# A change to a kernel

A Trainium2 kernel in Tile. Each change is traced through the code before it is run; then its result is given, and at the end why.

## The inputs

From the reference program:

~~~python
D_MODEL = 1024
BATCH = 1
SEQ = 256
DEPTH = 1
GRID_W = 64
CTX_LEN = 256
D_MIX = D_MODEL
D_FOURIER = D_MIX // 4
FOURIER_GROUPS = 4
D_FG = D_FOURIER // FOURIER_GROUPS
HEAD_DIM = 64
NA_HEADS = (D_MIX // 2) // HEAD_DIM
D_NA = NA_HEADS * HEAD_DIM
D_CONV = D_MIX - D_FOURIER - D_NA
CONV_WIDTH = 3
D_IN_PROJ = D_FOURIER + 3 * D_NA + 3 * D_CONV
NA_KH = 8
NA_KW = 16
NA_QB = 16
NA_KB = 32
N_GROUPS = 4
EXPERTS_PER_GROUP = 8
N_EXPERTS = N_GROUPS * EXPERTS_PER_GROUP
TOP_K = 2
D_EXPERT = 512
EPS = 1e-6
NEG_INF = -1e30
kernel_name = "hybrid_fourier_natten_shortconv_hmoe_dit"
_drawn_inputs = setup_inputs
def setup_inputs(seed: int = 0) -> dict:
    key = jax.random.key(seed)
    ks = jax.random.split(key, 24)
    d = D_MODEL
    nrm = lambda k, shape, s: jax.random.normal(k, shape, jnp.float32) * s
    return {
        "x": nrm(ks[0], (BATCH, SEQ, d), 1.0),
        "c": nrm(ks[1], (BATCH, d), 1.0),
        "ctx": nrm(ks[2], (BATCH, CTX_LEN, d), 1.0),
        "c_ctx": nrm(ks[3], (d,), 1.0),
        "w_ada": nrm(ks[4], (DEPTH, d, 6 * d), 0.5 * d ** -0.5),
        "b_ada": nrm(ks[5], (DEPTH, 6 * d), 0.02),
        "norm1": 1.0 + nrm(ks[6], (DEPTH, d), 0.05),
        "norm2": 1.0 + nrm(ks[7], (DEPTH, d), 0.05),
        "w_in": nrm(ks[8], (DEPTH, d, D_IN_PROJ), d ** -0.5),
        "w_fourier": nrm(ks[9], (DEPTH, D_FOURIER, D_FOURIER), D_FOURIER ** -0.5),
        "w_conv": nrm(ks[10], (DEPTH, CONV_WIDTH, D_CONV), CONV_WIDTH ** -0.5),
        "rpb": nrm(ks[11], (DEPTH, NA_HEADS, 2 * NA_KH - 1, 2 * NA_KW - 1), 0.1),
        "w_out": nrm(ks[12], (DEPTH, D_MIX, d), D_MIX ** -0.5),
        "w_rg": nrm(ks[13], (DEPTH, d, N_GROUPS), d ** -0.5),
        "b_rg": nrm(ks[14], (DEPTH, N_GROUPS), 0.01),
        "w_re": nrm(ks[15], (DEPTH, d, N_EXPERTS), d ** -0.5),
        "b_re": nrm(ks[16], (DEPTH, N_EXPERTS), 0.01),
        "w_gate": nrm(ks[17], (DEPTH, N_EXPERTS, d, D_EXPERT), d ** -0.5),
        "w_up": nrm(ks[18], (DEPTH, N_EXPERTS, d, D_EXPERT), d ** -0.5),
        "w_down": nrm(ks[19], (DEPTH, N_EXPERTS, D_EXPERT, d), D_EXPERT ** -0.5),
        "norm_final": 1.0 + nrm(ks[20], (d,), 0.05),
    }
def setup_inputs(seed=0):
    import zlib
    import numpy as np
    out = dict(_drawn_inputs(seed))
    spreads = {}
    factors = {'norm2': 2.891, 'rpb': 8.0, 'b_rg': 8.0, 'b_re': 5.854}
    for name, (base, spread) in spreads.items():
        noise = np.random.default_rng([zlib.crc32(name.encode()), seed]).standard_normal(out[name].shape)
        drawn = base * np.exp(spread * noise) if base else spread * noise
        out[name] = __import__('jax').numpy.asarray(drawn.astype(out[name].dtype))
    for name, factor in factors.items():
        out[name] = (out[name] * factor).astype(out[name].dtype)
    return out
~~~

## The kernel

This version passes the check below. Parts that the changes do not touch are left out, as marked.

~~~python
import math
from contextlib import ExitStack
import numpy as np
import concourse.bass as bass
import concourse.tile as tile
from concourse import mybir
from concourse.masks import make_identity
from concourse._compat import with_exitstack
F32 = mybir.dt.float32
F32R = mybir.dt.float32r
BF16 = mybir.dt.bfloat16
I32 = mybir.dt.int32
U32 = mybir.dt.uint32
AF = mybir.ActivationFunctionType
OP = mybir.AluOpType
AX = mybir.AxisListType
PSUM = bass.MemoryType.PSUM
P = 128
D = 1024
SEQ = 256
NJ = D // P
HEADS = 8
DH = 64
GW = 64
ROWS = SEQ // GW
# ... lines 26 to 31 left out
NEG = -1e30
# ... lines 33 to 36 left out
CA = {}
_n = 0
for _name, _w in (("c", 8), ("cc", 8), ("n1", 8), ("b1", 16), ("mask", 64), ("g8", 128), ("rp", 56),
                  ("n2", 8), ("b2", 16), ("nf", 8), ("conv", 6), ("br", 40), ("wr", 320)):
    CA[_name] = slice(_n, _n + _w)
    _n += _w
CA_W = _n
CB = {}
_n = 0
for _name, _w in (("dft", 512), ("bd", 256), ("wf", 512)):
    CB[_name] = slice(_n, _n + _w)
    _n += _w
CB_W = _n
@with_exitstack
def tile_kernel(ctx: ExitStack, tc: tile.TileContext, x, cx, small_a, small_b, b_g1, b_g2, w_ada, w_in, w_out, w_gu, w_dn, out):
    nc = tc.nc
    PE, DVE, ACT, POOL, SP = nc.tensor, nc.vector, nc.scalar, nc.gpsimd, nc.sync
    ctx.enter_context(tc.manual_schedule())
    keep = ctx.enter_context(tc.tile_pool(name="keep", bufs=1, side="left"))
    slabs = ctx.enter_context(tc.tile_pool(name="slabs", bufs=1, side="left"))
    pro = ctx.enter_context(ExitStack())
    pp = pro.enter_context(tc.tile_pool(name="pre", bufs=1, side="right"))
    ps = pro.enter_context(tc.tile_pool(name="ps", bufs=1, space=PSUM))
    def bank(shape=(P, 512)):
        return ps.tile(list(shape), F32, name="b", tag="b", bufs=8)
    def blk(i, n=P):
        return slice(i * n, (i + 1) * n)
    live = set()
    more = []
    def take(name, dt=F32):
        if more and more[-1] is None:
            more[-1] = name
            return more[0].tile([P, 4096], dt, name=name, tag="slab", bufs=1)
        assert len(live) < NSLAB, sorted(live)
        live.add(name)
        return slabs.tile([P, 4096], dt, name=name, tag="slab", bufs=NSLAB)
    def hold(name, dt=F32):
        t = take(name, dt)
        POOL.tensor_copy(t[:, 0:1], zero)
        return t
    queue = []
# ... lines 78 to 85 stand in the diff
    queue.reverse()
    loaded = {}
    spare = [0]
    def pump():
        while queue:
# ... lines 91 to 97 stand in the diff
            queue.pop()
            if kind == "ctx":
                for t in range(2):
                    SP.dma_start(cs[:, t, :], src[blk(t), :])
            elif piece:
# ... lines 103 to 109 stand in the diff
                    SP.dma_start(v[0][:, q, :, a:b], v[1][:, q, :, a:b])
            elif kind == "gu1" and i == NE - 1:
                v = [w.rearrange("p (s j f) -> p s j f", s=2, j=4) for w in (loaded[kind, i], src)]
                for j in range(4):
                    SP.dma_start(v[0][:, :, j, :], v[1][:, :, j, :])
            else:
                SP.dma_start(loaded[kind, i], src)
    def drop(*names):
        for n in names:
            if more and more[-1] == n:
                more[-1] = None
            else:
                live.remove(n)
    xs = keep.tile([P, 2, D], F32, name="xs")
    sa = keep.tile([P, CA_W], F32, name="sa")
    rg = sa[:, 0:256]
    SP.dma_start(sa, small_a)
    for t in range(2):
        SP.dma_start(xs[:, t, :], x[blk(t), :])
    slab_c = take("c")
    cs = slab_c[:, 0:2048].rearrange("p (t f) -> p t f", t=2)
# ... lines 131 to 139 stand in the diff
    r1 = ct.rearrange("p m n -> p (m n)")
    bq = slab_g[:, 3332:3844]
    for q in range(2):
        ACT.dma_start(bq[32 * q:32 * q + 1, :], b_g1[q:q + 1])
    slab_a = take("a")
    bt = slab_a[:, 0:3072].rearrange("p (h r c) -> p h r c", h=HEADS, r=6)
    qt = slab_a[:, 3072:4096].rearrange("p (m n) -> p m n", m=4)
    rq = [slab_a[:, 3072 + 128 * i:3200 + 128 * i] for i in range(2)]
    ut = take("u").rearrange("p (j n) -> p j n", j=NJ)
    uhl = [take("uh", F32R).rearrange("p (j n) -> p j n", j=NJ), take("ul", F32R).rearrange("p (j n) -> p j n", j=NJ)]
    acc = pp.tile([P, 2048], F32, name="acc")
    pump()
    ident = keep.tile([P, P], F32, name="ident")
    make_identity(nc, ident)
    ones = keep.tile([P, P], F32, name="ones")
    DVE.memset(ones, 1.0)
    onesb = keep.tile([P, P], BF16, name="onesb")
    DVE.memset(onesb, 1.0)
    cst = keep.tile([P, 8], F32, name="cst")
    eps, zero, rr, most = cst[:, 0:1], cst[:, 1:2], cst[:, 2:4], cst[:, 4:5]
    DVE.memset(eps, EPS)
    DVE.memset(zero, 0.0)
    DVE.memset(sct, 0.0)
    io_i = acc[:, 0:P].bitcast(I32)
    POOL.iota(io_i, pattern=[[1, P]], base=0, channel_multiplier=-1)
    iota_e = keep.tile([P, NE], F32, name="iota_e")
    POOL.iota(iota_e, pattern=[[1, NE]], base=0, channel_multiplier=0, allow_small_or_imprecise_dtypes=True)
    iota_r = keep.tile([P, CAP], F32, name="iota_r")
    POOL.tensor_scalar(iota_r, iota_e[:, 0:CAP], -OFF, None, op0=OP.add)
    trib = keep.tile([P, P], BF16, name="trib")
    POOL.tensor_scalar(trib, io_i, 0.0, None, op0=OP.is_gt)
    def inv_rms(dst, ss):
        ACT.activation(dst, ss, AF.Sqrt, bias=eps, scale=1.0 / D)
        DVE.reciprocal(dst, dst)
    def normalise(src):
        for s in range(2):
            st = pp.tile([P, 2], F32, name="st", bufs=2)
            ACT.activation(xnb[s], src[:, s, :], AF.Square, accum_out=st[:, 0:1])
            inv_rms(st[:, 1:2], st[:, 0:1])
            DVE.tensor_scalar(xnb[s], src[:, s, :], st[:, 1:2], None, op0=OP.mult)
    def transposed(n0):
        for s in range(2):
            for h in range(2):
                pt = bank((P, 4, P))
                for j in range(4):
                    PE.transpose(pt[:, j, :], xnb[s][:, blk(4 * h + j)], ident)
                (ACT.copy if h else DVE.tensor_copy)(ut[:, 4 * h:4 * h + 4, n0 + s * P:n0 + (s + 1) * P], pt)
    ACT.activation(sct[:, :, 0], sa[:, CA["c"]], AF.Silu)
    ACT.activation(sct[:, :, 1], sa[:, CA["cc"]], AF.Silu)
    scx = keep.tile([P, NJ], F32, name="scx")
    DVE.tensor_copy(scx, sct[:, :, 0])
    normalise(xs)
    transposed(0)
    g8 = slab_a[0:96, 3328:3392].bitcast(BF16)
    DVE.tensor_copy(g8, sa[0:96, CA["g8"]])
    rp = sa[0:96, CA["rp"]]
    rpb3 = slab_a[0:96, 3392:3420].bitcast(BF16)
    rh = slab_a[0:96, 3420:3448].bitcast(BF16)
    rt = slab_a[0:96, 3448:3504]
    DVE.tensor_copy(rpb3[0:32], rp[0:32])
    for i in (1, 2):
        s = slice(32 * i, 32 * i + 32)
        DVE.tensor_copy(rh[s], rp[s])
        DVE.tensor_tensor(rt[s], rp[s], rh[s], OP.subtract)
        if i == 1:
            DVE.tensor_copy(rpb3[s], rt[s])
        else:
            DVE.tensor_copy(rh[s], rt[s])
            DVE.tensor_tensor(rpb3[s], rt[s], rh[s], OP.subtract)
    def band(g):
        pb = bank((64, 8, 64))
        for i in range(8):
            ck = 8 * g + i
# ... lines 213 to 223 stand in the diff
            for q in range(4):
                PE.matmul(pa[blk(q, 32), 0:128], sct[:, j, :], w[:, j, blk(q)], start=(j == 0), stop=(j == NJ - 1))
        drop(f"ada0_{t}")
    def columns(r, n, pick):
        pt = bank((P, n // P, P))
        for cb in range(n // P):
# ... lines 230 to 239 stand in the diff
    def first_rows(c):
        pa = bank()
        ada_pe(c, pa)
        pump()
        ACT.copy(rq[c % 2], pa[:, 0:128])
    def first_columns(c):
        js = blk(c, 2)
        columns(rq[c % 2], 128, lambda v: DVE.tensor_tensor(m1[:, :, :, js], v[:, 0:2, :, 0].rearrange("p s (k c) -> p s k c", k=2),
                                                               b1[:, None, :, js].to_broadcast([P, 2, 2, 2]), OP.add))
        n1 = sa[:, CA["n1"]][:, js]
        DVE.scalar_tensor_tensor(a1[:, :, js], a1[:, :, js], 1.0, n1[:, None, :].to_broadcast([P, 2, 2]), op0=OP.add, op1=OP.mult)
    def modulate(s, *js):
        n = slice(s * SEQ, (s + 1) * SEQ)
        for j in js:
            u = ut[:, j, n]
            DVE.tensor_scalar(u, u, a1[:, s, j:j + 1], sh1[:, s, j:j + 1], op0=OP.mult, op1=OP.add)
            ACT.copy(uhl[0][:, j, n], u)
        for j in js:
            DVE.tensor_tensor(uhl[1][:, j, n], ut[:, j, n], uhl[0][:, j, n].bitcast(F32), OP.subtract)
    pieces = [("ada1", t, 2 * t + jj, h) for t in range(4) for jj in range(2) for h in range(2)]
    pieces += [("ada2", t, 4 * (t % 2) + jj, 0) for t in range(3) for jj in range(4)]
    def sums(n):
        for _ in range(n):
            kind, t, j, h = pieces.pop(0)
            k = 2 if kind == "ada1" else 4
            w = loaded[kind, t].rearrange("p (j f) -> p j f", j=k)[:, j % k, blk(h, D)]
            a = acc[:, blk(h, D)] if kind == "ada1" else acc2
            if j == 0:
                DVE.tensor_scalar(a, w, scx[:, j:j + 1], None, op0=OP.mult)
            else:
                DVE.scalar_tensor_tensor(a, w, scx[:, j:j + 1], a, op0=OP.mult, op1=OP.add)
            if j % k == k - 1 and (h == 1 or kind == "ada2"):
                drop(f"{kind}_{t}")
# ... lines 273 to 283 stand in the diff
    split = {}
    def ahead(n):
        while len(split) <= min(n, len(chunks) - 1):
            kind, i, c = chunks[len(split)]
            src = loaded[kind, i][:, blk(c, 1024)]
            ws = pp.tile([P, 2, 1024], F32R, name="ws", tag="ws", bufs=3)
            ACT.copy(ws[:, 0], src)
            DVE.tensor_tensor(ws[:, 1], src, ws[:, 0].bitcast(F32), OP.subtract)
            split[kind, i, c] = ws
            if c == 3:
                drop(f"{kind}_{i}")
                pump()
    def project(i, c, outs, mid=None):
        ahead(min(chunks.index(("in", i, c)) + 1, 19))
        ws = split["in", i, c].rearrange("p s (j f) -> p s j f", j=2)
        for jj in range(2):
            j = 2 * c + jj
            for parts in outs:
                for m, (po, cols, toks, wst) in enumerate(parts):
                    for n, (a, b) in enumerate(TERMS):
                        wv, uv = ws[:, a if wst else b, jj, cols], uhl[b if wst else a][:, j, toks]
                        PE.matmul(po, wv if wst else uv, uv if wst else wv, start=(j == 0 and m == 0 and n == 0),
                                  stop=(j == NJ - 1 and m == len(parts) - 1 and n == 2))
            if mid and jj == 0:
                mid()
    XT, ALL = slice(0, SEQ), slice(0, 512)
    ahead(0)
    first_rows(0)
    first_columns(0)
    modulate(0, 0, 1)
    normalise(cs)
    pf, pg = bank((P, 2, SEQ)), bank((P, 2, SEQ))
    fgb = [[(pf[:, t, :], XT, blk(t), False) for t in range(2)], [(pg[:, m, :], blk(2 + m), XT, True) for m in range(2)]]
    pk = [bank() for m in range(4)]
    keys = [[(pk[m], blk(m), ALL, True)] for m in range(4)]
    for c in range(4):
        project(0, c, fgb)
        if c == 0:
            transposed(SEQ)
            drop("c")
            pump()
        modulate(1, 2 * c, 2 * c + 1)
        if c < 3:
            first_rows(c + 1)
        def mid():
            first_columns(c + 1)
            modulate(0, 2 * c + 2, 2 * c + 3)
            band(2 * c)
            band(2 * c + 1)
        def last():
            band(6)
            band(7)
        if c == 3:
            drop("u")
            DVE.tensor_copy(ft, pf)
            ACT.copy(gbt, pg)
            slab_kv = hold("kv")
            spare[0] = 0
            pump()
        if c == 1:
            spare[0] = 1
        project(1, c, keys, mid if c < 3 else last)
    def mixed(j, src):
        ACT.copy(cat[:, 0, j, :], src)
        DVE.tensor_tensor(cat[:, 1, j, :], src, cat[:, 0, j, :].bitcast(F32), OP.subtract)
    kt = slab_kv[:, 0:2048].rearrange("p (m n) -> p m n", m=4)
# ... lines 350 to 423 stand in the diff
            for hh in range(2):
                h = 2 * m + hh
# ... lines 426 to 435 stand in the diff
        first, last = i == 20, i == 27
        ws = split["out", n // 4, n % 4].rearrange("p s (h f) -> p s h f", h=2)
        for t in ts:
            for h in range(2):
                if first:
# ... lines 441 to 540 stand in the diff
    ACT.activation(rr, zero.to_broadcast([P, 2]), AF.Sqrt)
    lg = keep.tile([P, 2, 8 + NE], F32, name="lg")
    gl, le = lg[:, :, 0:8], lg[:, :, 8:]
    ss = keep.tile([P, 4], F32, name="ss")
    junk = pp.tile([P, 2, D], F32, name="junk", tag="ws", bufs=3)
    mg = keep.tile([P, 2, 8], F32, name="mg")
    ig = keep.tile([P, 2, 8], U32, name="ig")
    sm = keep.tile([P, 2, 16], F32, name="sm")
    ng = keep.tile([P, 2, NG], F32, name="ng")
    me = keep.tile([P, 2, 8], F32, name="me")
    ie = keep.tile([P, 2, 8], U32, name="ie")
    oh = keep.tile([P, 2, 2, NE], F32, name="oh")
    msk = keep.tile([P, 2, NE], BF16, name="msk")
    cmb = keep.tile([P, 2, NE], F32, name="cmb")
    rk = keep.tile([P, 2, NE], F32, name="rk")
# ... lines 556 to 562 stand in the diff
            (DVE.tensor_copy if h else ACT.copy)(x1t[:, 4 * h:4 * h + 4, blk(t)], pt)
        for h in range(2):
            ACT.activation(junk[:, t, blk(h, 512)], xs[:, t, blk(h, 512)], AF.Square, accum_out=ss[:, 2 * t + h:2 * t + h + 1])
        DVE.tensor_tensor(rr[:, t:t + 1], ss[:, 2 * t:2 * t + 1], ss[:, 2 * t + 1:2 * t + 2], OP.add)
        inv_rms(rr[:, t:t + 1], rr[:, t:t + 1])
    pls = {}
    def logits(t):
        pl = pls[t] = bank((P, 40))
        for j in range(NJ):
            PE.matmul(pl, x1t[:, j, blk(t)], wr[:, j, :], start=(j == 0), stop=(j == NJ - 1))
    def route(t):
        lv = le[:, t, :].rearrange("p (g e) -> p g e", g=NG)
        return [lambda: DVE.scalar_tensor_tensor(lg[:, t, :], pls[t], rr[:, t:t + 1], lb, op0=OP.mult, op1=OP.add),
                lambda: DVE.max(mg[:, t, :], gl[:, t, :]),
                lambda: DVE.max_index(ig[:, t, :], mg[:, t, :], gl[:, t, :]),
                lambda: DVE.tensor_tensor(ng[:, t, :], iota_e[:, 0:NG], ig[:, t, 0:1].to_broadcast([P, NG]), OP.not_equal),
                lambda: DVE.scalar_tensor_tensor(lv, ng[:, t, :, None].to_broadcast([P, NG, EPG]), NEG, lv, op0=OP.mult, op1=OP.add),
                lambda: DVE.max(me[:, t, :], le[:, t, :]),
                lambda: DVE.max_index(ie[:, t, :], me[:, t, :], le[:, t, :]),
                lambda: DVE.tensor_tensor(oh[:, t], iota_e[:, None, :].to_broadcast([P, 2, NE]), ie[:, t, 0:2, None].to_broadcast([P, 2, NE]), OP.is_equal),
                lambda: DVE.tensor_tensor(msk[:, t, :], oh[:, t, 0, :], oh[:, t, 1, :], OP.add)]
    drop("kv", "f")
    pump()
    mix(6, (0,))
    mix(7, (0,))
    mix(5, (1,))
    x1(0)
    mix(6, (1,))
    logits(0)
    mix(7, (1,))
    drop("cat")
    pump()
    r0, r1 = route(0), route(1)
    for f in r0[:4]:
        f()
    x1(1)
    for f in r0[4:]:
        f()
    logits(1)
    def onehot(g, st, *ts):
        for t in ts or (slice(0, 2),):
            r = rk[:, t, 4 * g:4 * g + 4]
            n = list(st[:, t].shape)
            DVE.tensor_tensor(st[:, t], r[..., None].to_broadcast(n), iota_r[:, None, :].to_broadcast(n) if len(n) == 3 else
                              iota_r[:, None, None, :].to_broadcast(n), OP.is_equal)
        return st
    fsr = keep.tile([P, 2, 4, CAP], F32, name="fsr")
    def place(t, p):
        return [lambda: DVE.scalar_tensor_tensor(rk[:, t, :], msk[:, t, :], -OFF, p, op0=OP.mult, op1=OP.add),
                lambda: onehot(0, fsr, t),
                lambda: DVE.tensor_scalar(fsr[:, t], fsr[:, t], rr[:, t:t + 1], None, op0=OP.mult)]
    pr = [bank((P, NE)) for _ in range(3)]
    PE.matmul(pr[0], trib, msk[:, 0, :], start=True, stop=True)
    p0 = place(0, pr[0])
    for i, f in enumerate(r1):
# ... lines 618 to 625 left out
    DVE.tensor_reduce(most, pr[2], axis=AX.X, op=OP.max)
    over = keep.tile([P, 1], I32, name="over")
    DVE.tensor_scalar(over, most, float(CAP), None, op0=OP.is_gt)
    ge = keep.tile([P, 2, NG], F32, name="ge")
    for t in range(2):
        DVE.tensor_scalar(sm[:, t, 1:2], mg[:, t, 0:1], -1.0, None, op0=OP.mult)
        ACT.activation(ge[:, t, :], gl[:, t, 0:4], AF.Exp, bias=sm[:, t, 1:2], scale=1.0, accum_out=sm[:, t, 2:3])
    DVE.tensor_tensor(sm[:, :, 6:7], me[:, :, 1:2], me[:, :, 0:1], OP.subtract)
    ACT.activation(sm[:, :, 7:8], sm[:, :, 6:7], AF.Exp)
    DVE.tensor_scalar(sm[:, :, 8:9], sm[:, :, 7:8], 1.0, None, op0=OP.add)
    DVE.tensor_tensor(sm[:, :, 8:9], sm[:, :, 8:9], sm[:, :, 2:3], OP.mult)
    DVE.reciprocal(sm[:, :, 10:11], sm[:, :, 8:9])
    DVE.tensor_tensor(sm[:, :, 11:12], sm[:, :, 10:11], sm[:, :, 7:8], OP.mult)
    DVE.tensor_tensor(oh, oh, sm[:, :, 10:12, None].to_broadcast([P, 2, 2, NE]), OP.mult)
    DVE.tensor_tensor(cmb, oh[:, :, 0, :], oh[:, :, 1, :], OP.add)
    pro.close()
    more += [ctx.enter_context(tc.tile_pool(name="more", bufs=1, side="right")), None]
    pump()
    mo = ctx.enter_context(tc.tile_pool(name="mo", bufs=1, side="right", reuse_waits="tile"))
    pm = ctx.enter_context(tc.tile_pool(name="pm", bufs=1, space=PSUM))
    def mbank(shape=(P, 512), tag="b"):
        return pm.tile(list(shape), F32, name="m", tag=tag, bufs={"b": 7, "f": 1}[tag])
# ... lines 648 to 650 left out
    def group(g):
# ... lines 652 to 654 left out
        if g:
            DVE.tensor_tensor(sr, st, rr[:, :, None, None].to_broadcast([P, 2, 4, CAP]), OP.mult)
        xg = mo.tile([P, NJ, P], F32, name="xg", tag="xg")
        for h in range(2):
            pg = mbank((P, 4, P))
            for j in range(4):
                jj = 4 * h + j
                for t in range(2):
                    PE.matmul(pg[:, j, :], xs[:, t, jj * P:(jj + 1) * P], sr[:, t], start=(t == 0), stop=(t == 1))
            for j in range(4):
                jj = 4 * h + j
                if j % 2:
                    ACT.activation(xg[:, jj, :], pg[:, j, :], AF.Identity, bias=sh2[:, 0, jj:jj + 1], scale=a2[:, 0, jj:jj + 1])
                else:
                    DVE.tensor_scalar(xg[:, jj, :], pg[:, j, :], a2[:, 0, jj:jj + 1], sh2[:, 0, jj:jj + 1], op0=OP.mult, op1=OP.add)
        sw = mo.tile([P, 2, 4, CAP], F32, name="sw", tag="sw")
        POOL.tensor_tensor(sw, st, cmb[:, :, 4 * g:4 * g + 4, None].to_broadcast([P, 2, 4, CAP]), OP.mult)
        pg = mbank((P, 2, P))
        for t in range(2):
            PE.transpose(pg[:, t, :], sw[:, t], ident)
        sl = mo.tile([P, 2, P], F32, name="sl", tag="sl")
        ACT.copy(sl, pg)
        yg = mo.tile([P, D], F32, name="yg", tag="yg")
# ... lines 678 to 683 left out
    def hidden(e, fill={}, work=None):
        g, i = divmod(e, 4)
        xg = state[g][0]
        wgu = [loaded[f"gu{h}", e].rearrange("p (s j f) -> p s j f", s=2, j=4) for h in range(2)]
        pg = mbank((P, 2, P))
        for j in range(NJ):
            for q in range(4):
                PE.matmul(pg[32 * q:32 * q + 32], xg[:, j, CAP * i:CAP * (i + 1)], wgu[j // 4][:, :, j % 4, q * P:(q + 1) * P],
                          start=(j == 0), stop=(j == NJ - 1))
            if j % 4 == 3:
                drop(f"gu{j // 4}_{e}")
                pump()
            for k in fill.get(j, ()):
                work(k)
        sg = mo.tile([P, P], F32, name="sg", tag="sg", bufs=2)
        ACT.activation(sg, pg[:, 0, :], AF.Silu)
        hh = mo.tile([P, P], F32, name="hh", bufs=2)
        DVE.tensor_tensor(hh, pg[:, 1, :], sg, OP.mult)
        pt = mbank((P, P))
        PE.transpose(pt, hh, ident)
        ht = mo.tile([P, P], F32, name="ht", bufs=2)
        DVE.tensor_copy(ht, pt)
        return ht
    def project_down(e, ht, yg, i):
        wdn = loaded["dn", e].rearrange("p (q k f) -> p q k f", q=4, k=4)
# ... lines 709 to 712 left out
        drop(f"dn_{e}")
        pump()
        for q in range(4):
            dst, src = yg[32 * i:32 * i + 32, blk(q, 256)], pd[32 * q:32 * q + 32, :]
            if e >= NE - 4:
                DVE.tensor_tensor(dst, src, g2b[32 * i:32 * i + 32, blk(q, 256)], OP.mult)
            else:
                (ACT.copy if q % 2 else DVE.tensor_copy)(dst, src)
# ... lines 721 to 724 left out
    def gain_rows():
        for h in range(2):
            pb = mbank((P, 4, P))
            for j in range(4):
                PE.matmul(pb[:, j, :], sa[:, CA["nf"]][:, 4 * h + j:4 * h + j + 1].to_broadcast([P, P]), ident, start=True, stop=True)
            ACT.copy(nfb[:, blk(h, 512)], pb)
    def gate_rows():
        for q in range(4):
            pb = mbank((P, 256))
            PE.matmul(pb, ones[32 * q:32 * q + 1, :], rg[32 * q:32 * q + 1, :], start=True, stop=True)
            ACT.copy(g2b[:, blk(q, 256)], pb)
    def overflow():
        late = mo.tile([P, 2, NE], F32, name="late")
        DVE.scalar_tensor_tensor(late, rk, CAP - OFF - 0.5, cmb, op0=OP.is_gt, op1=OP.mult)
        for t in range(2):
            xt = mo.tile([P, D], F32, name="xt", tag="yg")
            DVE.tensor_scalar(xt, xs[:, t, :], rr[:, t:t + 1], None, op0=OP.mult)
            xf = mo.tile([P, NJ, P], F32, name="xf", tag="xg")
            for j in range(NJ):
                pt = mbank((P, P), "f")
                PE.transpose(pt, xt[:, blk(j)], ident)
                DVE.tensor_scalar(xf[:, j, :], pt, a2[:, 0, j:j + 1], sh2[:, 0, j:j + 1], op0=OP.mult, op1=OP.add)
            for e in range(NE):
                gu = w_gu[e].rearrange("h p (s j f) -> p h s j f", s=2, j=4)
                dn = w_dn[e].rearrange("p (q k f) -> p q k f", q=4, k=4)
                for k in range(4):
                    pg = mbank((P, 2, P), "f")
                    for s in range(2):
                        w = mo.tile([P, NJ, P], F32, name="fw", tag="yg")
                        for h in range(2):
                            POOL.dma_start(w[:, 4 * h:4 * h + 4, :], gu[:, h, s, :, blk(k)])
# ... lines 756 to 784 left out
    junk, sl1 = fin[:, 2 * D:2 * D + 512], fin[:, 2 * D + 512:2 * D + 768].rearrange("p (t n) -> p t n", t=2)
# ... lines 786 to 788 left out
    for t in range(2):
        for h in range(2):
            hs = blk(h, 512)
            DVE.tensor_tensor(junk, yp[2 * t + h], g2b[:, hs], OP.mult)
            DVE.tensor_tensor(xs[:, t, hs], xs[:, t, hs], junk, OP.add)
    py = {}
# ... lines 795 to 826 left out
    def add(q, a, b):
# ... lines 828 to 868 left out
def _constants():
    n = np.arange(SEQ)
    th = 2.0 * np.pi * ((n[:, None] * n[None, :]) % SEQ) / SEQ
    dft = np.concatenate([np.cos(th)[:, 0:129], np.sin(th)[:, 1:128]], axis=1).reshape(2, P, 256).transpose(1, 0, 2).reshape(P, 512)
    m = np.arange(64)
    ph = 2.0 * np.pi * ((m[:, None] * m[None, :]) % 64) / 64
    scale = 1.0 / math.sqrt(SEQ * 64)
    bd = np.zeros((P, 2, P))
    for i in range(2):
        s = slice(64 * i, 64 * i + 64)
        bd[s, 0, s] = np.cos(ph) * scale
        bd[s, 1, s] = -np.sin(ph) * scale
# ... lines 881 to 883 left out
    mask = np.tile(np.where(valid, 0.0, NEG), (2, 1))
# ... lines 885 to 892 left out
def kernel(**inputs):
# ... lines 894 to 898 left out
    dft, bd, mask, g8 = _constants()
# ... lines 900 to 902 left out
    a2 = wa[:, 4096:6144].reshape(2, 4, P, 2, 1024).transpose(3, 0, 2, 1, 4).reshape(4, P, 4096)
    w_ada = np.concatenate([a0, a1, a2])
    wi = a["w_in"][0].reshape(NJ, P, 2560).transpose(1, 0, 2)
    groups = [np.r_[0:256, 1792:2048], np.r_[768:1280], np.r_[256:768], np.r_[1280:1792], np.r_[2048:2560]]
    w_in = np.stack([wi[:, :, g].reshape(P, 4096) for g in groups])
# ... lines 908 to 911 left out
    sa = np.zeros((P, CA_W), np.float32)
# ... lines 913 to 943 left out
~~~

## The check

Each version is built for the chip and then run in the instruction-level simulator with its race detector on. The run must end, and the outputs must be finite and agree with the reference within bounds. A version can fail by a data race, a semaphore race, a deadlock, NaN or inf, wrong values, a read of memory that it has not written, or a refusal by the build. The simulator fills memory that was never written with NaN and refuses most reads of bytes that still belong to an earlier tile. Tile gives a tile its slot at its first write; tiles of one tag take their slots in the order in which the code first writes them, while other ready work may be reordered; a deadlock over slots is found when the kernel is built. The race detector takes semaphore waits and drains, with what follows from them, as order. Queue order serves between TensorE's matmuls and transposes, except in the row-tile case below; on another engine it does not order a compute instruction's write after an earlier compute instruction's read, whatever the distance. It also counts as data races, when nothing orders them, two engines on one PSUM bank and 32-partition quadrant, reads included; two matmuls from different row tiles of one tiling mode into one bank and quadrant; and two Pool instructions in which different Q7 cores both read or both write the same 16 partitions, the cores being counted from each operand's start partition. A wait on an engine's compute instruction covers its earlier compute instructions. Most reads of SBUF or PSUM bytes last written under another tensor's name are refused, padding included.

## Change 1, to the kernel above

~~~diff
--- before.py
+++ after.py
@@ -78,8 +78,8 @@
     for c in range(4):
         queue += [("ada0", c, w_ada[c]), ("in", 0, c)] + ([("ctx", 0, cx)] if c == 0 else []) + [("in", 1, c)]
     first = [("ada1", t, w_ada[4 + t]) for t in range(4)]
-    queue += [("in", 3, w_in[3])] + first[0:2] + [("in", 2, w_in[2]), first[2], ("in", 4, w_in[4]), first[3]]
-    queue += [("small", 0, small_b)] + [("ada2", t, w_ada[8 + t]) for t in range(2)]
+    queue += [("in", 3, w_in[3]), ("small", 0, small_b)] + first[0:2] + [("in", 2, w_in[2]), first[2], ("in", 4, w_in[4]), first[3]]
+    queue += [("g2", 0, b_g2)] + [("ada2", t, w_ada[8 + t]) for t in range(2)]
     queue += [("out", 0, w_out[0])] + [("ada2", t, w_ada[8 + t]) for t in range(2, 4)] + [("out", 1, w_out[1])]
     for e in range(NE):
         queue += [("gu0", e, w_gu[e, 0]), ("gu1", e, w_gu[e, 1]), ("dn", e, w_dn[e])]
@@ -91,7 +91,7 @@
             kind, i, src = queue[-1]
             piece = kind == "in" and i < 2
             name = "f" if kind == "small" else f"{kind}_{i}"
-            if not (kind == "ctx" or name in live):
+            if not (kind in ("ctx", "g2") or name in live):
                 if NSLAB - len(live) <= spare[0] and (not more or more[-1]):
                     return
                 loaded[kind, i] = take(name)
@@ -103,7 +103,8 @@
                 SP.dma_start(loaded[kind, i][:, blk(src, 1024)], w_in[i][:, blk(src, 1024)])
             elif kind == "small":
                 SP.dma_start(loaded[kind, i][:, 0:CB_W], src)
-                SP.dma_start(rg[0:P:32, :], b_g2)
+            elif kind == "g2":
+                SP.dma_start(rg[0:P:32, :], src)
             elif kind == "dn" and i == NE - 1:
                 v = [w.rearrange("p (q k f) -> p q k f", q=4, k=4) for w in (loaded[kind, i], src)]
                 for q, a, b in PIECES:
@@ -131,9 +132,7 @@
     xnb = [slab_c[:, 2048:3072], slab_c[:, 3072:4096]]
     slab_g = take("g")
     ft = slab_g[:, 0:512].rearrange("p (t f) -> p t f", t=2)
-    tmp = slab_g[:, 0:512].rearrange("p (m n) -> p m n", m=2)
     gbt = slab_g[:, 512:1024].rearrange("p (m n) -> p m n", m=2)
-    g1b = slab_g[:, 1024:2048]
     cp = slab_g[:, 2048:2564].rearrange("p (m n) -> p m n", m=2)
     ct = slab_g[:, 2564:3076].rearrange("p (m n) -> p m n", m=2)
     sct = slab_g[:, 3076:3332].rearrange("p (j m) -> p j m", j=NJ)
@@ -213,11 +212,9 @@
             PE.matmul(pb[:, i, 0:56], g8[:, 63 - ck:127 - ck], rpb3, start=True, stop=True)
         src = pb[:, :, 0:56].rearrange("p c (h r) -> p h r c", r=7)
         for rl in range(2):
-            for hh in range(2):
-                hs = slice(4 * hh, 4 * hh + 4)
-                mk = sa[64 * rl:64 * rl + 64, CA["mask"]][:, 8 * g:8 * g + 8]
-                DVE.tensor_tensor(bt[64 * rl:64 * rl + 64, hs, :, 8 * g:8 * g + 8], src[:, hs, 1 - rl:7 - rl, :],
-                                  mk[:, None, None, :].to_broadcast([64, 4, 6, 8]), OP.add)
+            mk = sa[64 * rl:64 * rl + 64, CA["mask"]][:, 8 * g:8 * g + 8]
+            DVE.tensor_tensor(bt[64 * rl:64 * rl + 64, :, :, 8 * g:8 * g + 8], src[:, :, 1 - rl:7 - rl, :],
+                              mk[:, None, None, :].to_broadcast([64, HEADS, 6, 8]), OP.add)
     def ada_pe(t, pa):
         w = loaded["ada0", t].rearrange("p (j f) -> p j f", j=NJ)
         for j in range(NJ):
@@ -230,10 +227,12 @@
             PE.transpose(pt[:, cb, :], r[:, cb * P:(cb + 1) * P], ident)
         pick(pt.rearrange("p c (q r) -> p r q c", q=4))
     def spread(r, dst):
-        for q in range(2):
-            pb = bank()
-            PE.matmul(pb, ones[32 * q:32 * q + 1, :], r[32 * q:32 * q + 1, :], start=True, stop=True)
-            ACT.copy(dst[:, blk(q, 512)], pb)
+        for h in range(2):
+            pb = bank((P, 2, 256))
+            for k in range(2):
+                q = 2 * h + k
+                PE.matmul(pb[:, k, :], ones[32 * q:32 * q + 1, :], r[32 * q:32 * q + 1, :], start=True, stop=True)
+            ACT.copy(dst[:, blk(h, 512)], pb)
     m1 = slab_a[:, 3504:3536].rearrange("p (s k j) -> p s k j", s=2, k=2)
     b1 = sa[:, CA["b1"]].rearrange("p (k j) -> p k j", k=2)
     sh1, a1 = m1[:, :, 0, :], m1[:, :, 1, :]
@@ -273,11 +272,11 @@
                 pump()
     def sum_rows(a, n, bias=False):
         pa = bank()
-        if bias:
-            for q in range(2):
-                PE.matmul(pa[blk(q, 32), :], ones[32 * q:32 * q + 1, 0:32], bq[32 * q:32 * q + 1, :], start=True, stop=False)
         for q in range(4):
-            PE.matmul(pa[blk(q, 32), 0:n], ones[:, 0:32], a[:, blk(q, n)], start=(not bias or q > 1), stop=True)
+            if bias:
+                r = slice(32 * (q // 2), 32 * (q // 2) + 1)
+                PE.matmul(pa[blk(q, 32), 0:n], ones[r, 0:32], bq[r, blk(q % 2, n)], start=True, stop=False)
+            PE.matmul(pa[blk(q, 32), 0:n], ones[:, 0:32], a[:, blk(q, n)], start=not bias, stop=True)
         return pa
     TERMS = ((0, 0), (0, 1), (1, 0))
     chunks = [("in", i, c) for c in range(4) for i in (0, 1)] + [("in", i, c) for i in (3, 2, 4) for c in range(4)] + [("out", n // 4, n % 4) for n in range(NJ)]
@@ -350,74 +349,97 @@
     vt = slab_kv[:, 2048:4096].rearrange("p (m n) -> p m n", m=4)
     for m in range(4):
         ACT.copy(kt[:, m, :], pk[m])
+    slab_f = loaded["small", 0]
+    dft = slab_f[:, CB["dft"]].rearrange("p (t f) -> p t f", t=2)
+    bd = slab_f[:, CB["bd"]].rearrange("p (s f) -> p s f", s=2)
+    wf = slab_f[:, CB["wf"]].rearrange("p (m f) -> p m f", m=2)
+    w12 = slab_f[:, 1280:2304].rearrange("p (s m f) -> p s m f", s=2, m=2)
+    at = slab_f[:, 512:1024].rearrange("p (m f) -> p m f", m=2)
+    vo = slab_f[:, 1024:1280].rearrange("p (m f) -> p m f", m=2)
+    rg1 = slab_f[:, 2048:2304]
+    acc2 = slab_f[:, 2304:3328]
+    g1b = acc2
+    r2 = slab_f[:, 3328:3584]
+    yf = slab_f[:, 3584:4096].rearrange("p (m f) -> p m f", m=2)
+    pt2 = [slab_f[:, blk(i, 1024)].rearrange("p (k n) -> p k n", k=4) for i in range(2)]
+    def channels():
+        for s in range(2):
+            pj = bank((P, 2, 256))
+            for m in range(2):
+                PE.matmul(pj[:, m, :], bd[:, s, :], wf[:, m, :], start=True, stop=True)
+            ACT.copy(w12[:, s], pj)
+    def positions():
+        for m in range(2):
+            pj = bank((P, SEQ))
+            for t in range(2):
+                PE.matmul(pj, ft[:, t, blk(m)], dft[:, t, :], start=(t == 0), stop=(t == 1))
+            ACT.copy(at[:, m, :], pj)
+    def fourier():
+        ev, od = slice(0, 129), slice(129, 256)
+        for o in range(2):
+            pj = bank((P, SEQ))
+            for n, (m, s, c) in enumerate(((0, 0, ev), (1, 0, ev), (0, 1, od), (1, 1, od))):
+                PE.matmul(pj[:, c], w12[:, s, m, blk(o)], at[:, m, c], start=(n == 0), stop=(n == 3))
+            y, v = yf[:, o, :], vo[:, o, 0:127]
+            ACT.copy(v, pj[:, od])
+            ACT.copy(y[:, ev], pj[:, ev])
+            DVE.tensor_tensor(y[:, od], pj[:, 127:0:-1], v[:, ::-1], OP.subtract)
+            DVE.tensor_tensor(y[:, 1:128], pj[:, 1:128], v, OP.add)
     pv_ = [bank() for t in range(4)]
     vals = [[(pv_[t], ALL, blk(t), False)] for t in range(4)]
-    for c in range(4):
-        project(3, c, vals)
-        sums(3)
+    project(3, 0, vals)
+    sums(2)
+    project(3, 1, vals)
+    sums(2)
+    channels()
+    positions()
+    project(3, 2, vals)
+    sums(3)
+    fourier()
+    project(3, 3, vals)
+    sums(3)
     for t in range(4):
         ACT.copy(vt[:, t, :], pv_[t])
     pq = [bank((P, 2, SEQ)) for m in range(2)]
     quer = [[(pq[i][:, m, :], blk(2 * i + m), XT, True) for m in range(2)] for i in range(2)]
     for c in range(4):
         project(2, c, quer)
-        sums(1)
+        sums(2 if c < 2 else 1)
     for m in range(2):
-        ACT.copy(qt[:, 2 * m:2 * m + 2, :], pq[m])
-    pc, ph = bank((P, 2, SEQ)), bank((P, 2, SEQ))
-    slab_f = loaded["small", 0]
-    acc2 = slab_f[:, 2304:3328]
-    conv = [[(pj[:, m, :], blk(2 * i + m), XT, True) for m in range(2)] for i, pj in enumerate((pc, ph))]
-    project(4, 0, conv)
-    sums(2)
-    spare[0] = 1
-    pump()
-    project(4, 1, conv)
-    ACT.copy(r1, sum_rows(acc, 512, True))
-    sums(2)
-    project(4, 2, conv)
-    spread(r1, g1b)
-    sh2 = keep.tile([P, 1, NJ], F32, name="sh2")
-    a2 = keep.tile([P, 1, NJ], F32, name="a2")
-    columns(r1, 512, lambda v: DVE.tensor_tensor(sh2.rearrange("p o (q c) -> p (o q) c", q=2), v[:, 0, 2:4, :],
-                                               sa[:, CA["b2"]][:, 0:8].rearrange("p (q c) -> p q c", q=2), OP.add))
-    project(4, 3, conv)
-    sums(4)
-    drop("uh", "ul")
-    cat = hold("cat", F32R).rearrange("p (s j n) -> p s j n", s=2, j=NJ)
-    spare[0] = 0
-    pump()
+        (ACT.copy if m else DVE.tensor_copy)(qt[:, 2 * m:2 * m + 2, :], pq[m])
     pb2 = [acc[:, blk(i, 1024)].rearrange("p (t n) -> p t n", t=2) for i in range(2)]
     mxs = pp.tile([P, 8, 4], F32, name="mx")
-    def scores(*hs):
-        ms = {}
+    def stats(h, t):
+        return mxs[:, 2 * (h % 4) + t, :]
+    def scores(m):
         sc = {}
         for t in range(2):
-            for h in hs:
-                m, o = h // 2, DH * (h % 2)
-                sc[h, t] = bank()
-                PE.matmul(sc[h, t], qt[o:o + DH, m, blk(t)], kt[o:o + DH, m, :], start=True, stop=True)
+            for hh in range(2):
+                o = DH * hh
+                sc[t, hh] = bank()
+                PE.matmul(sc[t, hh], qt[o:o + DH, m, blk(t)], kt[o:o + DH, m, :], start=True, stop=True)
         for t in range(2):
-            for h in hs:
-                p, s = pb2[h % 2][:, t, :], sc[h, t]
-                mx = ms[h, t] = mxs[:, 2 * (h % 4) + t, :]
+            for hh in range(2):
+                h = 2 * m + hh
+                p, s, mx = pb2[hh][:, t, :], sc[t, hh], stats(h, t)
                 j0 = 2 - 2 * t
                 DVE.tensor_tensor_reduce(p[:, 0:256].rearrange("p (r c) -> p r c", r=4), s[:, 0:256].rearrange("p (r c) -> p r c", r=4),
                                          bt[:, h, j0:j0 + 4, :], -0.125, 3.0e38, OP.add, OP.min, mx[:, 0:1])
                 DVE.tensor_tensor_reduce(p[:, 256:512], s[:, 256:512], zero.to_broadcast([P, 256]), -0.125, mx[:, 0:1], OP.add, OP.min, mx[:, 1:2])
                 ACT.activation(p, p, AF.Exp, bias=mx[:, 1:2], scale=-1.0, accum_out=mx[:, 2:3])
+    def shares(m):
         for t in range(2):
-            for h in hs:
-                p, mx = pb2[h % 2][:, t, :], ms[h, t]
+            for hh in range(2):
+                p, mx = pb2[hh][:, t, :], stats(2 * m + hh, t)
                 DVE.reciprocal(mx[:, 3:4], mx[:, 2:3])
-                DVE.tensor_scalar(p, p, mx[:, 3:4], None, op0=OP.mult)
-    def ptrans(*hs):
-        for h in hs:
-            for t in range(2):
+                ACT.activation(p, p, AF.Copy, scale=mx[:, 3:4])
+    def ptrans(m):
+        for t in range(2):
+            for hh in range(2):
                 pt = bank((P, 4, P))
                 for k in range(4):
-                    PE.transpose(pt[:, k, :], pb2[h % 2][:, t, blk(k)], ident)
-                ACT.copy(pt2[h % 2][:, :, blk(t)], pt)
+                    PE.transpose(pt[:, k, :], pb2[hh][:, t, blk(k)], ident)
+                (ACT.copy if hh else DVE.tensor_copy)(pt2[hh][:, :, blk(t)], pt)
     def pv(m):
         po = bank((P, SEQ))
         for k in range(4):
@@ -426,10 +448,6 @@
                 PE.matmul(po[blk(hh, DH), :], vt[:, k, blk(h, DH)], pt2[hh][:, k, :], start=(k == 0), stop=(k == 3))
         mixed(2 + m, po)
     yo = {}
-    def fold(i):
-        for c in range(4):
-            w = loaded["out", i][:, blk(c, D)]
-            POOL.tensor_tensor(w, w, g1b, OP.mult)
     def mix(n, ts=(0, 1)):
         i = chunks.index(("out", n // 4, n % 4))
         ahead(i + 1)
@@ -441,100 +459,93 @@
                     yo[t, h] = bank()
                 for k, (a, b) in enumerate(TERMS):
                     PE.matmul(yo[t, h], cat[:, a, MIX[n], blk(t)], ws[:, b, h, :], start=(first and k == 0), stop=(last and k == 2))
-    dft = slab_f[:, CB["dft"]].rearrange("p (t f) -> p t f", t=2)
-    bd = slab_f[:, CB["bd"]].rearrange("p (s f) -> p s f", s=2)
-    wf = slab_f[:, CB["wf"]].rearrange("p (m f) -> p m f", m=2)
-    w12 = slab_f[:, 1280:2304].rearrange("p (s m f) -> p s m f", s=2, m=2)
-    fr = pp.tile([P, 2048], F32, name="fr", tag="ws", bufs=3)
-    at, yf = [fr[:, 512 * i:512 * (i + 1)].rearrange("p (m f) -> p m f", m=2) for i in range(2)]
-    vo = fr[:, 1024:1280].rearrange("p (m f) -> p m f", m=2)
-    pt2 = [slab_f[:, blk(i, 1024)].rearrange("p (k n) -> p k n", k=4) for i in range(2)]
-    scores(0, 1)
-    r2 = slab_f[:, 3328:3584]
+    def convolve():
+        wc = sa[:, CA["conv"]]
+        ACT.copy(ct, pc)
+        DVE.memset(cp[:, :, 0:SEQ + 2:SEQ + 1], 0.0)
+        DVE.tensor_tensor(cp[:, :, 1:SEQ + 1], ph, ct, OP.mult)
+        for m in range(2):
+            z = ct[:, m, :]
+            DVE.tensor_scalar(z, cp[:, m, 0:SEQ], wc[:, m:m + 1], None, op0=OP.mult)
+            for i in (1, 2):
+                DVE.scalar_tensor_tensor(z, cp[:, m, i:SEQ + i], wc[:, 2 * i + m:2 * i + m + 1], z, op0=OP.mult, op1=OP.add)
+            DVE.tensor_tensor(z, z, gbt[:, m, :], OP.mult)
+    pc, ph = bank((P, 2, SEQ)), bank((P, 2, SEQ))
+    conv = [[(pj[:, m, :], blk(2 * i + m), XT, True) for m in range(2)] for i, pj in enumerate((pc, ph))]
+    sh2 = keep.tile([P, 1, NJ], F32, name="sh2")
+    a2 = keep.tile([P, 1, NJ], F32, name="a2")
+    project(4, 0, conv)
+    ACT.copy(rg1, sum_rows(acc[:, 0:D], 256, True)[:, 0:256])
+    ACT.copy(r1[:, 0:256], sum_rows(acc[:, D:2 * D], 256)[:, 0:256])
+    ahead(chunks.index(("in", 4, 2)))
+    scores(0)
+    project(4, 1, conv)
+    columns(r1[:, 0:256], 256, lambda v: DVE.tensor_tensor(sh2.rearrange("p o (q c) -> p (o q) c", q=4), v[:, 0, :, :],
+                                                           sa[:, CA["b2"]][:, 0:8].rearrange("p (q c) -> p q c", q=4), OP.add))
+    shares(0)
+    sums(2)
+    project(4, 2, conv)
+    sums(2)
+    ptrans(0)
+    scores(1)
+    project(4, 3, conv)
+    drop("uh", "ul")
+    cat = hold("cat", F32R).rearrange("p (s j n) -> p s j n", s=2, j=NJ)
+    pump()
+    convolve()
+    shares(1)
+    ahead(20)
+    pv(0)
+    sums(2)
+    ptrans(1)
+    sums(2)
+    scores(2)
+    for o in range(2):
+        mixed(o, yf[:, o, :])
+    for m in range(2):
+        mixed(6 + m, ct[:, m, :])
+    drop("g")
+    pump()
     ACT.copy(r2, sum_rows(acc2, 256)[:, 0:256])
-    fold(0)
-    wc = sa[:, CA["conv"]]
-    ACT.copy(ct, pc)
-    DVE.memset(cp[:, :, 0:SEQ + 2:SEQ + 1], 0.0)
-    DVE.tensor_tensor(cp[:, :, 1:SEQ + 1], ph, ct, OP.mult)
-    for s in range(2):
-        pj = bank((P, 2, 256))
-        for m in range(2):
-            PE.matmul(pj[:, m, :], bd[:, s, :], wf[:, m, :], start=True, stop=True)
-        ACT.copy(w12[:, s], pj)
-    for m in range(2):
-        pj = bank((P, SEQ))
-        for t in range(2):
-            PE.matmul(pj, ft[:, t, blk(m)], dft[:, t, :], start=(t == 0), stop=(t == 1))
-        ACT.copy(at[:, m, :], pj)
-    for m in range(2):
-        z, y = ct[:, m, :], tmp[:, m, :]
-        POOL.tensor_scalar(z, cp[:, m, 0:SEQ], wc[:, m:m + 1], None, op0=OP.mult)
-        for i in (1, 2):
-            POOL.tensor_scalar(y, cp[:, m, i:SEQ + i], wc[:, 2 * i + m:2 * i + m + 1], None, op0=OP.mult)
-            POOL.tensor_tensor(z, z, y, OP.add)
-        POOL.tensor_tensor(z, z, gbt[:, m, :], OP.mult)
-    fold(1)
     pa = bank((P, 256))
     w = loaded["ada2", 3].rearrange("p (j f) -> p j f", j=4)
     for jj in range(4):
         for q in range(4):
             PE.matmul(pa[blk(q, 32), :], scx[:, 4 + jj:5 + jj].to_broadcast([P, 32]), w[:, jj, blk(q, 256)], start=(jj == 0), stop=(jj == 3))
     drop("ada2_3")
+    ahead(21)
+    pv(1)
+    shares(2)
+    DVE.tensor_tensor(rg, pa, rg, OP.add)
     sums(2)
-    DVE.tensor_tensor(rg, pa, rg, OP.add)
-    ahead(20)
-    ev, od = slice(0, 129), slice(129, 256)
-    for o in range(2):
-        pj = bank((P, SEQ))
-        for n, (m, s, c) in enumerate(((0, 0, ev), (1, 0, ev), (0, 1, od), (1, 1, od))):
-            PE.matmul(pj[:, c], w12[:, s, m, blk(o)], at[:, m, c], start=(n == 0), stop=(n == 3))
-        y, v = yf[:, o, :], vo[:, o, 0:127]
-        ACT.copy(v, pj[:, od])
-        ACT.copy(y[:, ev], pj[:, ev])
-        DVE.tensor_tensor(y[:, od], pj[:, 127:0:-1], v[:, ::-1], OP.subtract)
-        DVE.tensor_tensor(y[:, 1:128], pj[:, 1:128], v, OP.add)
-        mixed(o, y)
+    mix(0)
+    ptrans(2)
     sums(2)
-    ptrans(0, 1)
-    ahead(21)
-    scores(2, 3)
-    mix(0)
-    pv(0)
-    DVE.tensor_tensor(rg, sum_rows(acc2, 256)[:, 0:256], rg, OP.add)
-    mix(1)
-    ahead(23)
-    ptrans(2, 3)
-    for m in range(2):
-        mixed(6 + m, ct[:, m, :])
-    drop("g")
-    pump()
-    scores(4, 5)
-    mix(2)
+    scores(3)
     wr = sa[:, CA["wr"]].rearrange("p (j f) -> p j f", j=NJ)
     pl = bank((P, 40))
     for j in range(NJ):
         PE.matmul(pl[0:1, :], sh2[:, 0, j:j + 1], wr[:, j, :], start=(j == 0), stop=(j == NJ - 1))
     lb = keep.tile([P, 40], F32, name="lb")
-    pv(1)
+    mix(1)
     DVE.tensor_tensor(sa[0:1, CA["br"]], sa[0:1, CA["br"]], pl[0:1, :], OP.add)
+    columns(r2, 256, lambda v: DVE.tensor_tensor(a2.rearrange("p o (q c) -> p (o q) c", q=4), v[:, 0, :, :],
+                                               sa[:, CA["b2"]][:, 8:16].rearrange("p (q c) -> p q c", q=4), OP.add))
     pl = bank((P, 40))
     PE.matmul(pl, ones[0:1, :], sa[0:1, CA["br"]], start=True, stop=True)
+    pv(2)
+    shares(3)
     DVE.tensor_copy(lb, pl)
-    columns(r2, 256, lambda v: DVE.tensor_tensor(a2.rearrange("p o (q c) -> p (o q) c", q=4), v[:, 0, :, :],
-                                               sa[:, CA["b2"]][:, 8:16].rearrange("p (q c) -> p q c", q=4), OP.add))
     DVE.scalar_tensor_tensor(a2[:, 0, :], a2[:, 0, :], 1.0, sa[:, CA["n2"]], op0=OP.add, op1=OP.mult)
     DVE.tensor_tensor(wr, wr, a2[:, 0, :, None].to_broadcast([P, NJ, 40]), OP.mult)
-    ahead(25)
-    ptrans(4, 5)
-    scores(6, 7)
+    DVE.tensor_tensor(rg, sum_rows(acc2, 256)[:, 0:256], rg, OP.add)
+    spread(rg1, g1b)
     drop("a")
     pump()
+    mix(2)
+    ptrans(3)
     mix(3)
     mix(4)
-    ahead(27)
-    pv(2)
-    ptrans(6, 7)
     mix(5, (0,))
     pv(3)
     x1t = acc.rearrange("p (j n) -> p j n", j=NJ)
@@ -556,7 +567,8 @@
     def x1(t):
         for h in range(2):
             hs = blk(h, 512)
-            DVE.tensor_tensor(xs[:, t, hs], yo[t, h], xs[:, t, hs], OP.add)
+            DVE.tensor_tensor(junk[:, t, hs], yo[t, h], g1b[:, hs], OP.mult)
+            DVE.tensor_tensor(xs[:, t, hs], junk[:, t, hs], xs[:, t, hs], OP.add)
             pt = bank((P, 4, P))
             for j in range(4):
                 PE.transpose(pt[:, j, :], xs[:, t, blk(4 * h + j)], ident)
~~~

### Trace

1. Hunks in order.
- Queue: `small` moves up behind `in 3`; `b_g2` becomes a slot-free kind `g2` behind `ada1_3`.
- Slab `g`: `tmp` and its `g1b` go.
- `band`: one DVE add of [64, 8, 6, 8] replaces two of 4 heads.
- `spread`: four rows of 256, two per PSUM bank, instead of two rows of 512, one per bank.
- `sum_rows`: bias per q from `bq` rows 0 and 32, width n.
- Slab `f`: holds Fourier scratch, `rg1`, `acc2` and `g1b = acc2`. Fourier work moves into `project(3)`.
- Attention runs per head pair m; `shares` scales on ACT; `fold` goes.
- `convolve` runs on DVE.
- `x1` multiplies by `g1b`.

2. Is every slab loaded before it is read? NSLAB is left out; 9 is tried, since six early takes plus `ada0_0`, `in_0` and `in_1` make 9. With `in_3` taken at c=1, dropping `in_0` leaves 2 free against spare 1, so `f` is taken; dropping `in_1` gives `ada1_0`. `u` goes, `kv` enters, `ada1_1` follows: g, a, uh, ul, kv, in_3, f, ada1_0, ada1_1. Dropping `ada1_0` in the second `sums(2)` brings `in_2`; `in_3` gives way to `ada1_2`, `ada1_1` to `in_4`, `ada1_2` to `ada1_3` with `g2`. `loaded["small", 0]` exists before `slab_f` is formed. The last phase takes ada2_0, ada2_1, out_0, ada2_2, `cat`, ada2_3 and out_1 in time.

3. Do the `sums` counts match? `ada1` has 16 pieces: 2+2+3+3 in `project(3)` and 2+2+1+1 in `project(2)` give 16 before `sum_rows(acc[:, 0:D], ...)`. `ada2` has 12: 2+2, then 2+2, makes 8 before `ACT.copy(r2, ...)`; the last 2+2 restart at j == 0 and finish before the final `rg` add. The counts hold.

4. Could the `g2` DMA overwrite live constants? `rg` is `sa[:, 0:256]`, which covers c, cc, n1, b1, mask, g8 and part of rp. `g2` is popped after `ada1_3`; `band(7)` and `first_columns(3)` were issued in the c loop. Tile orders the write behind those reads.

5. Overlaps inside slab `f`: `at` (512:1024) covers `bd` and part of `wf`, but `channels()` has read them before `positions()` writes. `vo` covers the end of `wf`, also spent. `rg1` (2048:2304) lies in `w12`, last read in `fourier()`. `pt2` ends at 2048, so it spares `rg1`. `acc2` at 2304:3328 becomes `g1b` only after the final `sum_rows(acc2, 256)`. The tracked dependencies cover each reuse.

6. `sum_rows` with bias: for q = 0 and 1 the one-row matmul uses row tile 0, for q = 2 and 3 row tile 32, and each writes quadrant q only. No quadrant receives both; the following K=128 matmul is another tiling mode. `bq[r, blk(q % 2, 256)]` names bias elements 256q onward. This is sound.

7. `spread(rg1, g1b)`, first trip h=0: `pb = bank((P, 2, 256))` is 2048 bytes, exactly one bank.
- k=0 gives q=0: `ones[0:1, :]` with `r[0:1, :]`, row tile 0, output all 128 partitions, columns 0:256.
- k=1 gives q=1: `ones[32:33, :]` with `r[32:33, :]`, row tile 32, output all 128 partitions, columns 256:512 of the same bank.
Trip h=1 repeats this with row tiles 64 and 96.

8. Does anything order the two matmuls of one trip? Both read `rg1`, written earlier by one ACT copy, and `ones`; neither reads the other's output, and no other engine acts between them. Whatever wait the first needs also admits the second. The Trainium skill's PSUM page says that different row tiles may not access one bank at the same time, that software must synchronise them, and that such writes raise the collision. Different columns do not help, because the unit is bank × quadrant. Tile leaves two TensorE instructions in queue order, which is not enough across row tiles of one tiling mode that write one bank and quadrant; a PSUM tile of its own for each row tile would do. The removed form had `pb = bank()` per q, and `gate_rows` still takes one `mbank` per q. All four quadrants conflict in both trips.

9. Is the copy out legal? `ACT.copy(dst[:, blk(h, 512)], pb)` pairs [P, 512] with [P, 2, 256]: equal element counts, different shapes. Whether the builder insists on equal shapes is not shown, so this is left as a small chance of a refusal.

10. `g1b` after the drop: `drop("kv", "f")` and `pump()` precede `x1(0)` and `x1(1)`, which now read `g1b`. A tile release depends on all accessors, so a weight DMA that needs that slot waits for `x1(1)`. `x1(1)` needs `out_1`, already loaded and split by `ahead`, and no later SP load. No cycle follows from the printed lines; the cost is a delay.

11. PSUM slots near the end: `yo` keeps four banks from `mix(0)` on. `scores(3)` and `ptrans(3)` use the other four, each drained by DVE or ACT. Before that, `pc` and `ph` with four score banks make six. No wait cycle appears. In `mxs`, `scores(2)` reuses rows 0 to 3 after `shares(0)`, and `pb2` is rewritten after each `ptrans`.

12. `convolve` on DVE uses `ct` after `columns(r1[:, 0:256], ...)` has read `r1`, the same bytes; Tile orders this. `band` keeps three free dimensions. `ACT.activation(p, p, AF.Copy, scale=mx[:, 3:4])` has a per-partition scale, a form ScalarE takes.

13. Weighing: the pair in step 8 is unordered on every schedule and sits on the plain path, called once before `mix(2)`. The shape question in step 9 would come earlier but is only possible. The forecast is that the race detector will report two matmuls from row tiles 0 and 32 in one bank in `spread`.

Verdict before the run: it fails with a data race (chance of passing: 8 in 100).

### Result

The version failed with a data race.

~~~text
PsumBankConflict: PSUM bank conflict (core 0): PE WRITE(b_1507) and the earlier PE WRITE(b_1507) both use PSUM bank 0, partitions 0-31, and nothing orders them: the earlier instruction is PE instruction #950 and engine PE is only synchronized with PE instructions through #936. PSUM collision: two Tensor Engine matmuls from different row tiles (stationary operands at SBUF partitions 0 and 32, tiling mode 32x128) write the same PSUM bank quadrant (partitions 0-127 and 0-127) without ordering. The PE array runs different row tiles of one tiling mode concurrently; on trn2 this is NRT error 1004 (PSUM_COLLISION) at 4 or more fp32 columns per matmul and silently wrong sums at 1-2 columns.
Prior Instruction I-1508 :  PE Matmult wait:S[DVE_49]>=210 out=[dt.float32@b_1507_set:[[512, 128], [1, 256]]] in=[dt.float32@f_451_set+2048:[[4096, 1], [1, 256]], dt.float32@ones_100_set:[[128, 1], [1, 128]]] start_tensor_calc=True stop_tensor_calc=True tile_size=(32, 128) tile_position=(0, 0) 
Current Instruction I-1509 :  PE Matmult out=[dt.float32@b_1507_set+256:[[512, 128], [1, 256]]] in=[dt.float32@f_451_set+133120:[[4096, 1], [1, 256]], dt.float32@ones_100_set+4096:[[128, 1], [1, 128]]] start_tensor_calc=True stop_tensor_calc=True tile_size=(32, 128) tile_position=(32, 0)  update:S[PE_49]+=2
~~~

## Trying a fix

Steps 7 and 8 found this fault. The pair is q=0 and q=1 of `spread(rg1, g1b)`: `f_451_set+2048` and `+133120` are `rg1` rows 0 and 32, tile positions (0, 0) and (32, 0), both writing `b_1507` without order. Each q needs its own bank.

~~~diff
--- before.py
+++ after.py
@@ -228,10 +228,8 @@
         pick(pt.rearrange("p c (q r) -> p r q c", q=4))
     def spread(r, dst):
-        for h in range(2):
-            pb = bank((P, 2, 256))
-            for k in range(2):
-                q = 2 * h + k
-                PE.matmul(pb[:, k, :], ones[32 * q:32 * q + 1, :], r[32 * q:32 * q + 1, :], start=True, stop=True)
-            ACT.copy(dst[:, blk(h, 512)], pb)
+        for q in range(4):
+            pb = bank((P, 256))
+            PE.matmul(pb, ones[32 * q:32 * q + 1, :], r[32 * q:32 * q + 1, :], start=True, stop=True)
+            ACT.copy(dst[:, blk(q, 256)], pb)
     m1 = slab_a[:, 3504:3536].rearrange("p (s k j) -> p s k j", s=2, k=2)
     b1 = sa[:, CA["b1"]].rearrange("p (k j) -> p k j", k=2)
~~~

Four live tiles of tag `b` never share a bank, and a reused slot waits for its ACT copy, so no two row tiles meet. `yo` holds four of eight banks; the other four drain through `scores(3)`, the `rg` add and these copies, so two more tiles should not deadlock. `sum_rows` keeps its row tiles in different quadrants. The remaining risk is a hidden later fault, for instance in `x1` reading `g1b` after `drop("kv", "f")`; it looks small. Chance of passing: 87 in 100.

The patched version passed the check.

The run confirms the cure: each row tile in `spread` now writes its own bank, and the check passed; the patched version was not run on a chip. No order is added beyond slot reuse. The patch gives up the packing of two rows in one PSUM tile and the two copies of 512 columns, now four of 256. The rest of change 1 stands. The printed lines show no other place to mend.

## Why change 1 failed

The rule that decides the case is in the message and in the Trainium skill's PSUM page: matmuls from different row tiles of one tiling mode may not write one bank and quadrant unordered, disjoint columns or not. Before the change, `pb = bank()` stood inside the q loop of `spread` and gave each row tile its own bank.

A run on a chip would be harmed: 256 fp32 columns exceed the 4 at which error 1004 is measured on trn2.

The trace in hindsight. The forecast was right, and steps 7 and 8 decided it. The message bears out "Whatever wait the first needs also admits the second": only I-1508 carries a wait. One statement is false: step 9 says that nothing shows whether the builder insists on equal shapes, but `gain_rows` in the printed kernel, which passes, already has `ACT.copy(nfb[:, blk(h, 512)], pb)` with `pb = mbank((P, 4, P))`, the same kind of pairing. The build of the failing version also accepted the copy from [P, 2, 256] to [P, 512]; the report stands at I-1509, ahead of that copy, so the run does not show it executed. Recounted, `ada1` has 16 pieces, `ada2` has 12, and `rg1` at 2048:2304 lies in `w12`. Step 2 rests on a guessed NSLAB of 9, which is left out. The patched version ran with the hunks of steps 10 and 11 unaltered, so no deadlock was found there.

To carry over. When a change packs several matmul outputs into one PSUM tile, compare the start partitions of their stationary operands. Outputs from different row tiles of one tiling mode that share a 32-partition quadrant need separate banks or an explicit order, even where their columns are disjoint.
